# A change to a kernel

A Trainium2 kernel in raw Bass. Each change is traced through the code before it is run; then its result is given, and at the end why.

## The inputs

From the reference program:

~~~python
D_MODEL = 1024
BATCH = 1
SEQ = 256
DEPTH = 2
N_MIXERS = 2
PLE_DIM = 256
FFN_HIDDEN = ((8 * D_MODEL // 3 + 255) // 256) * 256
DA_HEADS = 8
DA_HEAD_DIM = D_MODEL // (2 * DA_HEADS)
Q_BLOCK = 128
NA_HEADS = 16
NA_HEAD_DIM = D_MODEL // NA_HEADS
GRID_W = 64
NA_KR = 8
NA_KC = 16
NORM_EPS = 1e-6
SUBLN_EPS = 1e-5
N_EVEN = (DEPTH + 1) // 2
N_ODD = DEPTH // 2
HEAD_DIM = 64
CONV_W = 3
A_W = D_MODEL // 2
B_W = D_MODEL - A_W
POOL_WINDOWS = (2, 4, 8, 16)
N_POOL = len(POOL_WINDOWS)
POOL_G = B_W // N_POOL
EV_IN_W = 3 * A_W + B_W
MIX_W = A_W + B_W
H_FOX = D_MODEL // (2 * HEAD_DIM)
H_MOBA = D_MODEL // (2 * HEAD_DIM)
H_ATT = H_FOX + H_MOBA
ATT_W = H_ATT * HEAD_DIM
OD_IN_W = 3 * ATT_W + H_FOX
ATTN_SCALE = HEAD_DIM ** -0.5
FOX_Q_BLOCK = 128
MOBA_BLOCK = 256
MOBA_TOPK = 3
MOBA_Q_CHUNK = 32
T5_BUCKETS = 32
T5_MAX_DIST = 128
FORGET_BIAS_INIT = 2.0
D_FF = 2816
RMS_EPS = 1e-6
_drawn_inputs = setup_inputs
def setup_inputs(seed=0):
    out = dict(first_inputs(seed))
    for name, value in second_inputs(seed + 1).items():
        if name != "x":
            out[name + "_2"] = value
    return out
def setup_inputs(seed=0):
    import zlib
    import numpy as np
    out = dict(_drawn_inputs(seed))
    spreads = {}
    factors = {'norm_ple': 5.121,
     'da_lambda_k1': 8.0,
     'da_lambda_q2': 8.0,
     'na_b_qkv': 3.552,
     'ffn_conv_b_2': 7.629}
    for name, (base, spread) in spreads.items():
        noise = np.random.default_rng([zlib.crc32(name.encode()), seed]).standard_normal(out[name].shape)
        drawn = base * np.exp(spread * noise) if base else spread * noise
        out[name] = jnp.asarray(drawn.astype(out[name].dtype))
    for name, factor in factors.items():
        out[name] = (out[name] * factor).astype(out[name].dtype)
    return out
~~~

## The kernel

This version passes the check below. Parts that the changes do not touch are left out, as marked.

~~~python
from contextlib import ExitStack
import numpy as np
import concourse.bass as bass
from concourse import mybir
F32 = mybir.dt.float32
F32R = mybir.dt.float32r
ALU = mybir.AluOpType
ACT = mybir.ActivationFunctionType
X = mybir.AxisListType.X
P = 128
D = 1024
S = 256
KT = D // P
TT = S // P
FFN = 2816
FT = FFN // P
HEADS = 16
PAIRS = HEADS // 2
DH = 64
# ... lines 20 to 23 left out
NEAR = 160
NEAR_AT = 96
RING = 3
# ... lines 27 to 30 left out
COL_CONV = (32, 32 + 3 * FT)
COL_CONVB = (32 + 6 * FT, 32 + 7 * FT)
COL_SUBLN = 32 + 8 * FT
# ... lines 34 to 38 left out
def make_plan():
    plan = []
    for layer in (0, 1):
        plan += [(f"v{layer}", "T", 4), (f"qk{layer}", "F", 8), (f"wo{layer}", "G", 4),
                 (f"ffn{layer}", "F", FT), (f"down{layer}", "D", 12),
                 (f"proj{layer}", "G", 1), (f"gate{layer}", "F", 4)]
    plan += [("ev", "F", 8), ("evout", "G", 4), ("ffn2", "F", FT), ("down2", "D", 12),
             ("v3", "T", 4), ("f3", "F", 1), ("qk3", "F", 8), ("wo3", "G", 4),
             ("ffn3", "F", FT), ("down3", "T", FT // 2)]
    start, at = {}, 0
    for name, kind, n in plan:
        start[name] = at
        at += n
    return plan, start, at
PLAN, START, NCHUNKS = make_plan()
# ... lines 54 to 58 left out
def width(c):
    for name, kind, n in PLAN:
        if START[name] <= c < START[name] + n:
            if name == "f3":
                return KT * F_W
            return 256 * D_TILES[(c - START[name]) % 3] if kind == "D" else CHUNK
FOURS = [name for name, _, _ in PLAN if name[:2] in ("wo", "v0", "v1", "v3") or name in ("evout", "down3")]
# ... lines 66 to 77 left out
UNITS = 2 * PAIRS
SC_BASE = (0, UNITS, 2 * UNITS)
TR_BASE = (0, PAIRS, PAIRS + UNITS)
PV_BASE = (0, PAIRS, 2 * PAIRS)
STEPS = 2 * (8 + 4)
MIX_BASE = {"wo0": 0, "wo1": 8, "evout": 16, "wo3": 19}
ATTENTIONS = (("qk0", "wo0", "v0"), ("qk1", "wo1", "v1"), ("qk3", "wo3", "v3"))
O_BUF, N_BUF = 0, 1
# ... lines 86 to 102 left out
def mixer_kernel(nc, w, cols, consts, evconst, out):
    with ExitStack() as ctx:
        def sb(name, shape, dt=F32, c=ctx):
            return c.enter_context(nc.sbuf_tensor(name, shape, dt))
# ... lines 107 to 113 left out
            xs = [sb(f"x{i}", [P, KT, 2, S], F32R, c) for i in range(2)]
        with ExitStack() as c:
            spare = [sb(f"spare{i}", [P, KT, 2, S], F32, c) for i in range(2)]
        ctx.enter_context(nc.sbuf_tensor("x_region", [P, 2 * KT * 2 * S], F32))
        with ExitStack() as c:
            nab = sb("nab", [P, HEADS, TT * NEAR], F32, c)
            nmask = sb("nmask", [P, TT * NEAR], F32, c)
        with ExitStack() as c:
            t5b = sb("t5b", [P, 8, 384], F32, c)
            fkey = sb("fkey", [P, 8, S], F32, c)
        with ExitStack() as c:
            dist = sb("dist", [P, TT * S], F32, c)
            onrm = sb("onrm", [P, TT, P], F32, c)
            osq = sb("osq", [P, TT, P], F32, c)
        ctx.enter_context(nc.sbuf_tensor("bias_region", [P, HEADS * 6 * GRID_W], F32))
        with ExitStack() as c:
            hid = sb("hid", [P, FT, 2, S], F32R, c)
            gu = sb("gu", [P, RING, 2, S], F32, c)
            acc = sb("acc", [P, RING, S], F32, c)
        with ExitStack() as c:
# ... lines 134 to 140 stand in the diff
        vbias = prob[:, 2:4, :].rearrange("p a b -> p (a b)")
        with ExitStack() as c:
            z = sb("z", [P, 12, S], F32, c)
            pool = sb("pool", [P, 3, 4, 16 + S], F32, c)
            cval = sb("cval", [P, 4, S], F32, c)
# ... lines 146 to 152 stand in the diff
        rst = sb("rst", [P, S])
        ones = sb("ones", [P, P])
        col = sb("col", [P, NCOLS])
        gcol = sb("gcol", [P, 88])
        gmid = sb("gmid", [P, KT])
        gsc = sb("gsc", [P, KT])
        cst = sb("cst", [P, NCONST])
        lamv = sb("lamv", [P, 4, DH])
        tiny = sb("tiny", [P, 16])
        nmax = sb("nmax", [P, UNITS, TT])
        sums = sb("sums", [P, UNITS, TT])
        rsum = sb("rsum", [P, UNITS, TT])
        ostat = sb("ostat", [P, 3, PAIRS, TT])
        half = sb("half", [P, 16])
        fquery = sb("fquery", [P, TT, 8])
        fsum = sb("fsum", [P, 8])
        ps = ctx.enter_context(nc.psum_tensor("ps", [P, 8, 512], F32))
        x0_in = [sem(f"x0_in{p}") for p in range(4)]
        w0_in = [sem(f"w0_in{a}") for a in range(4)]
        w1_in = [sem(f"w1_in{a}") for a in range(2)]
# ... lines 173 to 233 left out
        probT_ok = sem("probT_ok")
        pv_out = sem("pv_out")
# ... lines 236 to 239 left out
        mix_hi = sem("mix_hi")
        mix_lo = sem("mix_lo")
# ... lines 242 to 271 left out
        def bank(b):
            return ps[:, b, :]
# ... lines 274 to 291 left out
        def scaled_pair(p):
            return probT[:, p % 2, :].rearrange("p (k t) -> p k t", k=2)
# ... lines 294 to 296 left out
        def chunk_sources(name, i):
# ... lines 298 to 301 left out
            if KIND[name] == "D":
# ... lines 303 to 311 left out
                r = W[:, col0:col0 + 256].rearrange("(k p) n -> p k n", p=P)
                return [r[:, 0:4, :], r[:, 4:8, :]]
            row = 256 * (EVOUT_ORDER[i] if name in ("evout", "wo3") else i)
            r = W[row:row + 256, :].rearrange("(k p) n -> p k n", p=P)
            return [r[:, 0:1, :], r[:, 1:2, :]]
        def x_source(p):
            return w["x"][2 * p * P:(2 * p + 2) * P, :].rearrange("(k p) t -> p k t", p=P)
        def first_piece(t, q):
            if q < 4:
                return t[:, 0, 512 * q:512 * (q + 1)]
            return t[:, 1, D * (q - 4):D * (q - 3)]
        def chunk_slots(name, i):
            c = START[name] + i
            if KIND[name] in "TG":
                return [slot2(raw, c)[:, a:a + 1, :] for a in range(2)]
            s8 = slot8(raw, c, F_W if name == "f3" else 256)
            n = D_TILES[i % 3] if KIND[name] == "D" else KT
            return [s8[:, 0:n // 2, :], s8[:, n // 2:n, :]]
        EV_ORDER = (6, 7, 2, 3, 4, 5, 0, 1)
        EVOUT_ORDER = (2, 3, 0, 1)
        def qk_tile(name, i):
# ... lines 333 to 338 stand in the diff
            return (turn, jj - n) if jj >= n else (turn - 1, jj - n + RING)
        def ffn_chunks(engine, body):
            for jj in range(RING):
                body(0, jj)
            with engine.Fori(1, FT // RING) as turn:
                for jj in range(RING):
                    body(turn, jj)
            body(FT // RING, 0)
        gfin = spare[0][:, 0:2, :, :].rearrange("p a b t -> p (a b t)")
        def fsq(q):
            return spare[0][:, 4 + q, :, :].rearrange("p b t -> p (b t)")
        def hg_part(q):
            return spare[1][:, q, :, :].rearrange("p b t -> p (b t)")
        def y_part(q):
            return spare[1][:, 4 + q, :, :].rearrange("p b t -> p (b t)")
        def final_rstd(t):
            return fsum[:, 6 + t:7 + t]
        def gu_gate(i):
            return gu[:, i % RING, :, :].rearrange("p a b -> p (a b)")
        block = ctx.enter_context(nc.Block())
        @block.sync
        def _(sp):
# ... lines 361 to 368 left out
            for a in range(4):
                cs = slice((a % 2) * 512, (a % 2 + 1) * 512)
# ... lines 371 to 413 left out
        def _(gp):
# ... lines 415 to 423 left out
            nc.gpsimd.tensor_scalar(gsc[:], fin, D ** -0.5, None, ALU.mult).then_inc(gmid_ok, 1)
# ... lines 425 to 444 left out
            for layer in range(2):
                if layer == 0:
                    for j in range(PAIRS):
# ... lines 448 to 506 left out
        def _(ac):
# ... lines 508 to 512 left out
            def split(c, turn=0):
# ... lines 514 to 519 left out
                nc.scalar.copy(whi[:, c % RING, 0:n], raw[:, c % RING, 0:n]).then_inc(w_hi, 1)
            def split_first(q):
                ac.wait_ge(w0_in[q] if q < 4 else w1_in[q - 4], 16)
                nc.scalar.copy(first_piece(whi, q), first_piece(raw, q)
                               ).then_inc(w_hi if q in (3, 5) else first_hi, 1)
            def split_third():
                ac.wait_ge(w_in[2], 32)
                for kk in range(2):
                    nc.scalar.copy(slot2(whi, 2)[:, kk, :], slot2(raw, 2)[:, kk, :]
# ... lines 529 to 532 left out
            def split_p(layer):
                praw, phi, _ = p_parts(layer)
                ac.wait_ge(p_in, 16 * (layer + 1))
                nc.scalar.copy(phi, praw).then_inc(p_hi, 1)
# ... lines 537 to 542 left out
            def take_x(name, p):
                h_ready(name, p)
                if name == "mix1":
# ... lines 546 to 549 left out
                    nc.scalar.copy(xs[XBUF[name]][:, 2 * p:2 * p + 2, 0, :],
# ... lines 551 to 555 left out
            def squares(name, p):
# ... lines 557 to 564 left out
                nc.scalar.activation(square_tile(p), hpair(p), ACT.Square, scale=D ** -0.5
                                     ).then_inc(sq_ok, 1)
            def pair(name, p):
# ... lines 568 to 574 left out
            def scaled_hi(a, p0):
                for p in range(p0, p0 + 2):
                    ac.wait_ge(xn_ok, 4 * a + p + 1)
                    nc.scalar.copy(xs[N_BUF][:, 2 * p:2 * p + 2, 0, :], scaled_pair(p)
                                   ).then_inc(xn_hi, 1)
            def copy_out(name, i):
                c, at = START[name] + i, qk_tile(name, i)
                ac.wait_ge(w_used, c + 1)
                scale = 0.125 if i % 2 == 0 else 1.0
                if name == "qk0":
                    dst = qkT[:, at:at + 2, :].rearrange("p f t -> p (f t)")
# ... lines 586 to 589 left out
                if name == "qk3":
                    nc.scalar.activation(qkT[:, at:at + 2, :], ps[:, b0:b0 + 2, S:2 * S], ACT.Copy,
                                         scale=scale).then_inc(qk_half, 1)
                    return
                if i == 0:
                    ac.wait_ge(cst_ok, 1)
                for f in range(2):
                    ins = nc.scalar.activation(qkT[:, at + f, :], bank(b0 + f)[:, S:2 * S],
                                               ACT.Identity, bias=pcol(COL_BQK + at + f),
                                               scale=scale)
                ins.then_inc(qk_half, 1)
            def attention(a):
                base, units = SC_BASE[a], UNITS
                qk, wo, _ = ATTENTIONS[a]
                ob = xs[O_BUF]
                def exps(u):
                    ac.wait_ge(max_ok, base + u + 1)
                    for t in range(TT):
                        off, n = span(a, t)
                        ins = nc.scalar.activation(prob[:, u % 4, off:off + n],
                                                   prob[:, u % 4, off:off + n], ACT.Exp,
                                                   bias=nmax[:, u, t:t + 1],
                                                   accum_out=sums[:, u, t:t + 1])
                    ins.then_inc(exp_ok, 1)
# ... lines 614 to 623 stand in the diff
                        ins = nc.scalar.activation(osq[:, t, :], bank(7)[:, t * P:(t + 1) * P],
                                                   ACT.Square, accum_out=ostat[:, 0, j, t:t + 1])
                    ins.then_inc(o_sq, 1)
                def take_o(j):
                    if a == 0:
                        if j == 0:
                            ac.wait_ge(cst_ok, 1)
                        ac.wait_ge(o_tr, j + 1)
                        nc.scalar.activation(ob[:, j, 0, :], bank(7)[:, S:2 * S], ACT.Copy,
# ... lines 633 to 639 stand in the diff
                    if s % 2 == 0:
                        if a == 0 and s >= 8:
                            take_o(j - 2)
                        if a and 0 <= j - 1 < PAIRS:
                            take_T(2 * j - 1)
                        if 0 <= j < PAIRS:
                            exps(2 * j)
                        if a == 0 and 0 <= j - 1 < PAIRS:
                            take_T(j - 1)
# ... lines 649 to 656 stand in the diff
                            take_T(2 * j)
                        if s < 16:
                            copy_out(qk, s // 2)
                        if s < STEPS - 3:
                            split(START[qk] + s // 2 + RING)
                    if s == (STEPS - 2 if a else STEPS - 3):
                        split(last(wo) - 1 + RING)
            def ffn(layer):
                name = f"ffn{layer}"
                conv = layer >= 2
                c0, base = START[name], FT * layer
                def value(jj):
                    return acc[:, jj:jj + 1, :] if conv else gu[:, jj:jj + 1, 0, :]
                def hi(turn, jj):
                    j = RING * turn + jj
                    ac.wait_ge(mul_ok, base + 1 + j)
                    nc.scalar.copy(hid[:, bass.ds(j, 1), 0, :], value(jj)).then_inc(hid_hi, 1)
                def silu(turn, jj):
                    j = RING * turn + jj
                    if conv:
                        ac.wait_ge(conv_ok, FT * (layer - 2) + 1 + j)
                        at = acc[:, jj, :]
                    else:
                        ac.wait_ge(gu_ok, base + 1 + j)
                        at = gu[:, jj, 0, :]
                    nc.scalar.activation(at, at, ACT.Silu).then_inc(silu_ok, 1)
                def chunk(turn, jj):
# ... lines 684 to 686 left out
                    if conv:
# ... lines 688 to 690 left out
                        nc.scalar.copy(gu[:, jj, :, :], ps[:, b0:b0 + 2, S:2 * S]
# ... lines 692 to 708 left out
                    nc.scalar.copy(gu[:, jj, :, :], ps[:, b0:b0 + 2, S:2 * S]
# ... lines 710 to 715 left out
                if conv:
                    silu(FT // RING, 0)
                    hi(FT // RING - 1, RING - 1)
                hi(FT // RING, 0)
            def down(layer, name):
                for i in range(12):
                    if i % 3 == 2:
                        pair(name, i // 3)
                    split(START[f"down{layer}"] + i + RING)
            def final():
                for q in range(4):
# ... lines 727 to 730 left out
                    nc.scalar.activation(fsq(q), bank(q), ACT.Square, scale=D ** -0.5,
# ... lines 732 to 740 left out
            nc.scalar.copy(sums[:, 0, :], ones[:, 0:TT])
# ... lines 742 to 761 left out
            for layer in range(2):
                wo, gate = f"wo{layer}", f"gate{layer}"
# ... lines 764 to 777 left out
                for p in range(4):
                    pair(f"ffn{layer}", p)
                split(last(wo) + RING)
# ... lines 781 to 787 left out
                for i in range(4):
# ... lines 789 to 794 left out
                    if i < 3:
                        split(START[gate] + i + RING)
                        pair(target, i)
# ... lines 798 to 812 left out
            nc.scalar.copy(eb[:, 0:4, 0, :], ya[:]).then_inc(mix_hi, 1)
            splits("evout", 1)
            for p in range(4):
                pair("ffn2", p)
# ... lines 817 to 834 left out
            for p in range(4):
                pair("ffn3", p)
# ... lines 837 to 841 left out
        def _(ve):
# ... lines 843 to 855 left out
            def half_split(c, part):
                ve.wait_ge(w_hi, c + 1)
                n = width(c) // 2
                cs = slice(part * n, (part + 1) * n)
# ... lines 860 to 863 left out
            def split_first(q):
                if q < 2:
                    ve.wait_ge(piece_hi, q + 1)
                elif q in (3, 5):
# ... lines 868 to 890 left out
            def lo_x(name, p):
                n, x = NORM[name], xs[XBUF[name]]
                if name == "mix1":
                    pair = slice(2 * p, 2 * p + 2)
                    ve.wait_ge(x_hi, 8 * n + 2 * p + 2)
                    nc.vector.tensor_tensor(x[:, pair, 1, :], xg[:, pair, :],
                                            x[:, pair, 0, :].bitcast(F32), ALU.subtract
# ... lines 898 to 1025 left out
            def lambdas():
                ve.wait_ge(lam_in, 16)
                for i in range(2):
                    ins = nc.vector.tensor_tensor_reduce(
                        out=onrm[:, 0, i * DH:(i + 1) * DH], in0=lamv[:, 2 * i, :],
# ... lines 1031 to 1062 left out
            def attention(a):
                base, units = SC_BASE[a], UNITS
                qk, wo, _ = ATTENTIONS[a]
                ob = xs[O_BUF]
                def near(row):
                    return row.rearrange("p (t k) -> p t k", t=TT)[:, :, 0:NEAR]
                def bias_max(u):
# ... lines 1070 to 1073 left out
                    elif u >= 4:
# ... lines 1075 to 1082 left out
                    elif a == 1:
# ... lines 1084 to 1103 left out
                    if a < 2:
                        rows = near(pr) if a else pr.rearrange("p (t k) -> p t k", t=TT)
                        ins = nc.vector.tensor_reduce(nmax[:, u, :], rows, X, ALU.max, negate=True)
# ... lines 1107 to 1135 left out
                    else:
                        for t in range(TT):
                            off, n = span(a, t)
                            pr = prob[:, u % 4, off:off + n]
                            ins = nc.vector.tensor_scalar(pr, pr, rsum[:, u, t:t + 1], None,
                                                          ALU.mult)
                    ins.then_inc(prob_ok, 1)
                def norm_o(j):
                    ve.wait_ge(o_rstd, j + 1)
                    if j:
                        ve.wait_ge(o_tr, j)
                    for t in range(TT):
                        ins = nc.vector.tensor_scalar(onrm[:, t, :], bank(7)[:, t * P:(t + 1) * P],
                                                      ostat[:, 2, j, t:t + 1], None, ALU.mult)
                    ins.then_inc(o_norm, 1)
                def lo_out(j):
                    ve.wait_ge(mix_hi, MIX_BASE[wo] + j + 1)
                    if a == 0:
                        ins = nc.vector.scalar_tensor_tensor(
                            out=ob[:, j, 1, :], in0=bank(7)[:, S:2 * S], scalar=pcol(COL_SUBLN),
# ... lines 1156 to 1162 stand in the diff
                    ve.wait_ge(v_ok, 4 * a + 4)
                    nc.vector.memset(prob[:, :, NEAR:S], 0.0)
                if a == 0:
                    ve.wait_ge(lam_exp, 1)
                    link(nc.vector.tensor_tensor(tiny[:, 5:6], tiny[:, 3:4], tiny[:, 2:3],
                                                 ALU.subtract))
                    link(nc.vector.tensor_scalar(tiny[:, 4:5], tiny[:, 5:6], -LAM_INIT, None,
                                                 ALU.add))
                def add_halves(i):
                    ve.wait_ge(qk_half, 8 * (a - 1) + i + 1)
                    at, b0 = qk_tile(qk, i), 2 * (i % 2)
                    dst = qkT[:, at:at + 2, :]
                    nc.vector.scalar_tensor_tensor(
                        out=dst, in0=ps[:, b0:b0 + 2, 0:S], scalar=0.125 if i % 2 == 0 else 1.0,
                        in1=dst, op0=ALU.mult, op1=ALU.add).then_inc(copied, 1)
                for s in range(STEPS):
                    j = (s - 4) // 2
                    if s % 2 == 0:
                        if 0 <= j < PAIRS:
                            bias_max(2 * j)
                            bias_max(2 * j + 1)
                        if a == 0 and s >= 8:
                            lo_out(j - 2)
                        continue
# ... lines 1187 to 1194 stand in the diff
                        add_halves(s // 2)
                        if s > 1:
                            half_split(START[qk] + s // 2 - 1 + RING, 1)
                    elif 3 <= s < STEPS - 1:
                        split(START[qk] + s // 2 - 1 + RING)
                    if a == 0 and 0 <= j < PAIRS:
                        normalise(2 * j)
                        normalise(2 * j + 1)
                    if a == 0 and 0 <= j - 1 < PAIRS:
                        norm_o(j - 1)
            def ffn(layer):
                name = f"ffn{layer}"
                conv = layer >= 2
                c0, base = START[name], FT * layer
                def value(jj):
                    return acc[:, jj:jj + 1, :] if conv else gu[:, jj:jj + 1, 0, :]
                def lo(turn, jj):
                    j = RING * turn + jj
                    ve.wait_ge(hid_hi, base + 1 + j)
                    nc.vector.tensor_tensor(hid[:, bass.ds(j, 1), 1, :], value(jj),
                                            hid[:, bass.ds(j, 1), 0, :].bitcast(F32), ALU.subtract
                                            ).then_inc(hid_lo, 1)
                def mul(turn, jj):
                    j = RING * turn + jj
                    ve.wait_ge(silu_ok, base + 1 + j)
                    at = acc[:, jj, :] if conv else gu[:, jj, 0, :]
                    nc.vector.tensor_tensor(at, at, gu[:, jj, 1, :], ALU.mult).then_inc(mul_ok, 1)
                def taps(turn, jj):
# ... lines 1223 to 1225 left out
                    a, n = acc[:, jj, :], FT * (layer - 2) + 1 + j
# ... lines 1227 to 1234 left out
                def chunk(turn, jj):
# ... lines 1236 to 1239 left out
                    n = FT * layer + 1 + j
# ... lines 1241 to 1267 left out
                if conv:
                    taps(FT // RING, 0)
                mul(FT // RING, 0)
                lo(FT // RING - 1, RING - 1)
                lo(FT // RING, 0)
# ... lines 1273 to 1307 left out
            for layer in range(2):
                wo, gate = f"wo{layer}", f"gate{layer}"
                values(layer)
                attention(layer)
                updates(wo, WO_BANKS[wo], f"ffn{layer}")
# ... lines 1313 to 1353 left out
            def pooling():
                link(nc.vector.memset(pool[:, :, :, 0:16], 0.0))
                at = 0
                for level in range(4):
                    n, to = 1 << level, 2 if at == 1 else 1
                    link(nc.vector.tensor_tensor(pool[:, to, level:4, 16:16 + S],
                                                 pool[:, at, level:4, 16:16 + S],
                                                 pool[:, at, level:4, 16 - n:16 - n + S], ALU.add))
                    at = to
# ... lines 1363 to 1379 left out
            def pool_lo(g0):
                ve.wait_ge(mix_hi, MIX_BASE["evout"] + 1 + g0 // 2)
# ... lines 1382 to 1386 left out
                ins.then_inc(mix_lo, 1)
# ... lines 1388 to 1422 left out
            ve.wait_ge(mix_hi, MIX_BASE["evout"] + 3)
            nc.vector.tensor_tensor(eb[:, 0:4, 1, :], ya[:], eb[:, 0:4, 0, :].bitcast(F32),
                                    ALU.subtract).then_inc(mix_lo, 1)
# ... lines 1426 to 1474 left out
        def _(pe):
            mm = nc.tensor.matmul
            def x_ready(name, k):
                pe.wait_ge(x_lo, 8 * NORM[name] + k + 1)
            def sum_squares(name):
                n = NORM[name]
                if n == MID:
                    pe.wait_ge(both_ok, 1)
                    for a, src in enumerate((ssum[:, 0, :], cval[:, 0, :])):
                        for t in range(TT):
                            ins = mm(bank(SS)[:, 2 * a + t:2 * a + t + 1], src[:, t * P:(t + 1) * P],
# ... lines 1486 to 1491 left out
                for t in range(TT):
                    ins = mm(bank(SS)[:, t:t + 1], ssum[:, int(name == "mix1"), t * P:(t + 1) * P],
# ... lines 1494 to 1496 left out
            def spread_r(name):
# ... lines 1498 to 1501 left out
                for s in range(spreads_of(n)):
                    at = 0 if s else S
                    for t in range(TT):
                        ins = nc.tensor.transpose(bank(SS)[:, at + t * P:at + (t + 1) * P],
                                                  sq[:, s, t * P:(t + 1) * P], ident)
                ins.then_inc(r_out, 1)
            def three(dst, hi, lo, x, start, stop):
                mm(dst, hi, x[:, 0, :], start=start, stop=False)
                mm(dst, hi, x[:, 1, :], start=False, stop=False)
                return mm(dst, lo, x[:, 0, :], start=False, stop=stop)
            def times_hi(dst, hi, x, start, stop):
                return mm(dst, hi, x.rearrange("p a t -> p (a t)"), start=start, stop=stop)
            def times_lo(dst, lo, x):
                return mm(dst[:, 0:S], lo, x[:, 0, :], start=False, stop=False)
            def f_both(b, c, x, ready):
                hi, lo = slot8(whi, c), slot8(wlo, c)
                pe.wait_ge(w_lo, c + 1)
                for k in range(KT):
                    ready(k)
                    for f in range(2):
                        cs = slice(f * P, (f + 1) * P)
# ... lines 1523 to 1525 left out
            def f_tile(b, c, f, x, between=None, turn=0):
                hi, lo = slot8(whi, c), slot8(wlo, c)
                pe.wait_ge(w_lo, c + 1 + RING * turn)
                dst, cs = bank(b)[:, f * S:(f + 1) * S], slice(f * P, (f + 1) * P)
# ... lines 1530 to 1536 left out
            def f_chunk(b, c, name, fresh=False, turn=0, middle=None):
# ... lines 1538 to 1546 left out
                for k in range(KT):
                    x_ready(name, k)
                    for f in range(2):
                        cs = slice(f * P, (f + 1) * P)
# ... lines 1551 to 1553 left out
            def f_pair(banks, c, name):
                x = xs[XBUF[name]]
                for k0, k1 in ((0, 4), (4, 6), (6, KT)):
                    for i in range(2):
                        hi, lo = slot8(whi, c + i), slot8(wlo, c + i)
                        pe.wait_ge(w_lo, c + i + 1)
                        for k in range(k0, k1):
                            x_ready(name, k)
                            for f in range(2):
                                cs = slice(f * P, (f + 1) * P)
# ... lines 1564 to 1568 left out
            def wide_both(banks, c, x, ready):
                hi, lo = slot8(whi, c), slot8(wlo, c)
                pe.wait_ge(w_lo, c + 1)
                def by_hi(k, f):
                    return mm(bank(banks[f]), hi[:, k, f * P:(f + 1) * P],
                              x[:, k, :, :].rearrange("p a t -> p (a t)"),
                              start=k == 0, stop=k == KT - 1)
                def by_lo(k, f):
                    return mm(bank(banks[f])[:, 0:S], lo[:, k, f * P:(f + 1) * P], x[:, k, 0, :],
# ... lines 1578 to 1584 left out
            def wide_tile(b, c, f, x, between):
                hi, lo = slot8(whi, c), slot8(wlo, c)
                pe.wait_ge(w_lo, c + 1)
                dst, cs = bank(b), slice(f * P, (f + 1) * P)
                def by_hi(k):
                    return mm(dst, hi[:, k, cs], x[:, k, :, :].rearrange("p a t -> p (a t)"),
                              start=k == 0, stop=k == KT - 1)
                def by_lo(k):
                    return mm(dst[:, 0:S], lo[:, k, cs], x[:, k, 0, :], start=False, stop=False)
# ... lines 1594 to 1602 left out
            def wide_chunk(banks, c, x, nk, fresh=None, turn=0, start=True, stop=True,
# ... lines 1604 to 1606 left out
                cols = [slice(f * P, (f + 1) * P) for f in range(2)]
# ... lines 1608 to 1634 left out
            def g_tile(banks, c, kk, d, x, start, stop):
                hi, lo = slot2(whi, c), slot2(wlo, c)
                ds = slice(d * P, (d + 1) * P)
# ... lines 1638 to 1650 left out
            def g_last(name, banks, x, ds, between=None):
                c = last(name)
                pe.wait_ge(w_lo, c + 1)
                for d in ds:
# ... lines 1655 to 1660 left out
                    elif d % 2 == 1:
                        ins.then_inc(part_out, 1)
            def g_row(name, banks, kk, x, between):
                c = last(name)
                pe.wait_ge(w_lo, c + 1)
                for d in range(KT):
# ... lines 1667 to 1671 left out
                    elif kk == 1 and d % 2 == 1:
                        ins.then_inc(part_out, 1)
            def first_chunk(x, hi, lo, v_banks):
                def product(part, weights, kk, n, start):
                    cs = slice(n * 512, (n + 1) * 512)
                    for t in range(TT):
                        ins = mm(bank(v_banks[2 * t + n]), x[:, kk, part, t * P:(t + 1) * P],
                                 weights[:, kk, cs], start=start, stop=False)
                    return ins
                for kk in range(2):
                    pe.wait_ge(x_hi, kk + 1)
                    for n in range(2):
                        if kk == 0:
                            pe.wait_ge(piece_hi, n + 1)
                        elif n == 0:
# ... lines 1687 to 1702 left out
            def t_op(name, xname):
# ... lines 1704 to 1707 left out
                for i in range(4):
# ... lines 1709 to 1712 left out
                    def piece(kk, t, n):
                        k = 2 * i + kk
                        ts, cs = slice(t * P, (t + 1) * P), slice(n * 512, (n + 1) * 512)
                        dst, end = bank(v_banks[2 * t + n]), k == KT - 1
                        mm(dst, x[:, k, 0, ts], hi[:, kk, cs], start=(k == 0), stop=False)
                        mm(dst, x[:, k, 0, ts], lo[:, kk, cs], start=False, stop=False)
                        return mm(dst, x[:, k, 1, ts], hi[:, kk, cs], start=False, stop=end)
# ... lines 1720 to 1750 left out
            def ffn(layer):
                name = f"ffn{layer}"
                c0 = START[name]
                def chunk(turn, jj):
                    first = isinstance(turn, int) and turn == 0
                    fresh = first and jj == 0
                    if not first:
                        pe.wait_ge(sum_ok, FT * layer + 1 + jj + RING * (turn - 1))
                    elif jj:
# ... lines 1760 to 1768 left out
            def down(layer, name):
                base = FT * layer
                for i in range(12):
# ... lines 1772 to 1774 left out
                    if part == 0 and g < 3:
                        pe.wait_ge(sum_ok, base + FT - 2 + g)
# ... lines 1777 to 1782 left out
            def down_t():
                n_chunks = COUNT["down3"]
                for i in range(n_chunks):
# ... lines 1786 to 1788 left out
                    pe.wait_ge(hid_lo, 3 * FT + 2 * i + 2)
                    def piece(kk, t, n):
                        f = 2 * i + kk
                        ts, cs = slice(t * P, (t + 1) * P), slice(n * 512, (n + 1) * 512)
                        dst, end = bank(2 * t + n), f == FT - 1
                        mm(dst, hid[:, f, 0, ts], hi[:, kk, cs], start=False, stop=False)
                        mm(dst, hid[:, f, 0, ts], lo[:, kk, cs], start=False, stop=False)
                        return mm(dst, hid[:, f, 1, ts], hi[:, kk, cs], start=False, stop=end)
# ... lines 1797 to 1808 left out
            def attention(a):
                base, units = SC_BASE[a], UNITS
                qk, wo, _ = ATTENTIONS[a]
                x, ob = xs[N_BUF], xs[O_BUF]
                def scores(j):
                    if j % 2 == 0:
                        pe.wait_ge(copied, COPY_BASE[qk] + j + 2)
                    if j:
                        pe.wait_ge(sc_free, base + 2 * j)
                    at = pair_at(a, j)
                    for t in range(TT):
                        off, n = span(a, t)
                        ts = slice(t * P, (t + 1) * P)
                        for m in range(2):
                            rows = slice(DH * m, DH * (m + 1))
                            k0 = NEAR_AT * t if a == 1 else 0
                            ins = mm(bank(4 + m)[:, off:off + n], qkT[rows, at, ts],
                                     qkT[rows, 8 + at, k0:k0 + n], start=True, stop=True)
                            if t == 1:
                                ins.then_inc(sc_out, 1)
                def transposes(u):
                    k = TR_BASE[a] + u
                    pe.wait_ge(prob_ok, k + 1)
                    if k >= 1:
                        pe.wait_ge(probT_ok, k)
                    src = prob[:, (2 * u if a == 0 else u) % 4, :]
                    for kt in range(TT):
                        for t in range(TT):
                            off, n = span(a, t)
                            if a == 1:
                                off = NEAR * t
                            elif kt * P >= n:
                                continue
                            ins = nc.tensor.transpose(bank(6)[:, tcol(a, kt, t):
                                                              tcol(a, kt, t) + P],
                                                      src[:, off + kt * P:off + (kt + 1) * P],
                                                      ident)
                    ins.then_inc(prob_tr, 1)
                def times_v(j):
                    b = bank(7)
                    if a == 0:
                        pe.wait_ge(probT_ok, j + 1)
                        if j:
                            pe.wait_ge(mix_lo, j)
                        pt = probT[:, j % 2, :]
                        for t in range(TT):
                            for kt in range(TT):
                                ins = mm(b[:, t * P:(t + 1) * P],
                                         pt[:, tcol(a, kt, t):tcol(a, kt, t) + P],
                                         v[:, kt, j * P:(j + 1) * P], start=(kt == 0),
# ... lines 1859 to 1866 stand in the diff
                                q1 = q0 + NEAR
                            else:
                                q0, q1 = P * kt, S
# ... lines 1870 to 1877 stand in the diff
                    ins.then_inc(pv_out, 1)
                def o_transposes(j):
                    pe.wait_ge(o_norm, j + 1)
                    for t in range(TT):
                        ins = nc.tensor.transpose(bank(7)[:, S + t * P:S + (t + 1) * P],
                                                  onrm[:, t, :], ident)
# ... lines 1884 to 1903 stand in the diff
                    j = (s - 4) // 2
                    between = lambda: halfway(s)
                    if s == 2 and a:
                        pe.wait_ge(v_ok, 4 * a + 2)
                    if s == 4:
                        pe.wait_ge(v_ok, 4 * (a + 1))
                        if a == 0:
                            pe.wait_ge(const_in, 32)
                    if a == 0 and s % 2 == 0 and 0 <= j < PAIRS and j % 2:
                        scores(j)
                    if s < 16:
                        i = s // 2
                        if a:
                            if s % 2 == 0 and i >= 2:
                                pe.wait_ge(copied, COPY_BASE[qk] + i - 1)
                            if a == 1 and s == 0:
                                wide_both((0, 1), START[qk], x,
                                          lambda k: pe.wait_ge(xn_lo, 4 * a + k // 2 + 1))
                            elif a == 2 or s > 1:
                                wide_tile(2 * (i % 2) + s % 2, START[qk] + i, s % 2, x, between)
                            continue
# ... lines 1925 to 1929 left out
                        elif s > 1:
                            f_tile(QK_BANKS[i % 3], START[qk] + i, s % 2, x, between)
                    else:
# ... lines 1933 to 1935 left out
                        pe.wait_ge(mix_lo, MIX_BASE[wo] + min(2 * i + kk + 1 + (a > 0 and i == 3), 8))
                        at = pair_at(a, 2 * i)
                        if i == 3 and a == 0:
                            g_row(wo, WO_BANKS[wo], kk, ob[:, at + kk, :, :], between)
                        elif i < 3:
                            g_piece(wo, WO_BANKS[wo], i, kk, ob[:, at + kk, :, :], between,
                                    last_copy if s == 16 else None)
                        else:
                            g_last(wo, WO_BANKS[wo], [ob[:, at, :, :], ob[:, at + 1, :, :]],
                                   range(4 * kk, 4 * kk + 4), between)
                    if s % 2 == 0 and 0 <= j - 1 < PAIRS:
# ... lines 1947 to 1949 left out
            for _ in range(14):
                mm(bank(0)[:, 0:P], ones[:], ones[:], start=True, stop=True)
# ... lines 1952 to 1975 left out
            for i in range(2, COUNT["ev"]):
# ... lines 1977 to 1984 left out
                if i == 5:
                    pe.wait_ge(copied, COPY_BASE["ev"] + 4)
                    pe.wait_ge(ev_in, 32)
                    for g in range(4):
                        pe.wait_ge(pool_ok, min(g, 1) + 1)
                        mm(bank(EVOUT_BANKS[g])[:, 0:S], pw[:, g, :],
# ... lines 1991 to 1993 left out
            for i in range(3):
                pe.wait_ge(mix_lo, MIX_BASE["evout"] + (2, 2, 3)[i])
# ... lines 1996 to 2012 left out
            pe.wait_ge(sum_ok, 4 * FT - 1)
            for k in range(KT):
                for t in range(TT):
                    mm(bank(2 * t + k // 4)[:, (k % 4) * P:(k % 4 + 1) * P],
# ... lines 2017 to 2023 left out
def tcol(a, kt, t):
    if a == 1:
        return NEAR * kt + t * P
    return kt * S + t * P if a < 2 or kt == 0 else S
# ... lines 2028 to 2035 left out
    return (np.broadcast_to(a, (P, TT, NEAR)) for a in places)
def constants():
# ... lines 2038 to 2050 left out
    inv = np.broadcast_to(inv[None], (P, 4, S)).copy()
# ... lines 2052 to 2062 left out
def kernel(**inputs):
# ... lines 2064 to 2078 left out
    w_f = np.zeros((D, F_W), np.float32)
    w_f[:, 0:8] = i["od_w_in_2"][0, :, 3072:]
    arrays = {
# ... lines 2082 to 2089 left out
        "lam": np.stack([i[f"da_lambda_{n}"][0] for n in ("q1", "k1", "q2", "k2")]),
# ... lines 2091 to 2107 left out
    out = nc.dram_tensor("out", (S, D), F32, kind="ExternalOutput").ap()
    for layer, (qkv, wo) in enumerate((("da_w_qkv", "da_w_o"), ("na_w_qkv", "na_w_o"))):
        w[f"qk{layer}"], w[f"v{layer}"] = w[qkv], w[qkv][:, 2048:3072]
        w[f"wo{layer}"] = w[wo]
# ... lines 2112 to 2123 left out
    return r.results[0]["out"].reshape(1, S, D)
~~~

## The check

Each version is built for the chip and then run in the instruction-level simulator with its race detector on. The run must end, and the outputs must be finite and agree with the reference within bounds. A version can fail by a data race, a semaphore race, a deadlock, NaN or inf, wrong values, a read of memory that it has not written, or a refusal by the build. The simulator fills memory that was never written with NaN and refuses most reads of bytes that still belong to an earlier tile.

## Change 1, to the kernel above

~~~diff
--- before.py
+++ after.py
@@ -134,7 +134,7 @@
             qkT = sb("qkT", [P, 16, S], F32, c)
             v = sb("v", [P, TT, D], F32, c)
             prob = sb("prob", [P, 4, TT * S], F32, c)
-            probT = sb("probT", [P, 2, TT * S], F32, c)
+            probT = sb("probT", [P, 4, TT * S], F32, c)
             fbias = sb("fbias", [P, 8, 384], F32, c)
             frow = sb("frow", [8, S], F32, c)
         xg = qkT[:, 8:16, :]
@@ -146,7 +146,7 @@
             ya = sb("ya", [P, 4, S], F32, c)
             pw = sb("pw", [P, 4, P], F32, c)
             icnt = sb("icnt", [P, 4, S], F32, c)
-        region = max(2 * FT * S + 3 * RING * S, 16 * S + TT * D + 6 * TT * S + 8 * 384 + S)
+        region = max(2 * FT * S + 3 * RING * S, 16 * S + TT * D + 8 * TT * S + 8 * 384 + S)
         ctx.enter_context(nc.sbuf_tensor("mix_region", [P, region], F32))
         sq = sb("sq", [P, 2, 2 * S])
         ssum = sb("ssum", [P, 2, 2 * S])
@@ -333,6 +333,12 @@
             return 8 * (i % 2) + (2 * (i // 2) + (4 if name == "qk3" else 0)) % PAIRS
         def pair_at(a, j):
             return (j + 4) % PAIRS if a == 2 else j
+        def pv_half(j):
+            return bank(7)[:, S * (j % 2):S * (j % 2 + 1)]
+        def with_values(j):
+            if j == PAIRS:
+                return (PAIRS - 2, PAIRS - 1)
+            return (j - 2,) if 0 <= j - 2 < PAIRS - 2 else ()
         def earlier(turn, jj, n):
             if isinstance(turn, int) and RING * turn + jj < n:
                 return None
@@ -614,10 +620,13 @@
                 def take_T(u):
                     k = TR_BASE[a] + u
                     ac.wait_ge(prob_tr, k + 1)
-                    if k >= 2:
-                        ac.wait_ge(pv_out, k - 1 if a == 0 else PV_BASE[a] + u // 2)
+                    if a:
+                        ac.wait_ge(pv_out, PV_BASE[a] + max(u // 2 - 1, 0))
+                    elif k >= 2:
+                        ac.wait_ge(pv_out, k - 1)
                     n = (512, S + NEAR, 384)[a]
-                    nc.scalar.copy(probT[:, k % 2, 0:n], bank(6)[:, 0:n]).then_inc(probT_ok, 1)
+                    nc.scalar.copy(probT[:, k % (4 if a else 2), 0:n], bank(6)[:, 0:n]
+                                   ).then_inc(probT_ok, 1)
                 def square_o(j):
                     ac.wait_ge(pv_out, j + 1)
                     for t in range(TT):
@@ -633,7 +642,7 @@
                                              scale=pcol(COL_SUBLN)).then_inc(mix_hi, 1)
                     else:
                         ac.wait_ge(pv_out, PV_BASE[a] + j + 1)
-                        nc.scalar.copy(ob[:, pair_at(a, j), 0, :], bank(7)[:, 0:S]
+                        nc.scalar.copy(ob[:, pair_at(a, j), 0, :], pv_half(j)
                                        ).then_inc(mix_hi, 1)
                 for s in range(STEPS):
                     j = (s - 4) // 2
@@ -649,8 +658,9 @@
                         if 0 <= j < PAIRS:
                             exps(2 * j + 1)
                     else:
-                        if a and 0 <= j - 1 < PAIRS:
-                            take_o(j - 1)
+                        if a:
+                            for pair in with_values(j):
+                                take_o(pair)
                         if a == 0 and 0 <= j - 1 < PAIRS:
                             square_o(j - 1)
                         if a and 0 <= j < PAIRS:
@@ -1156,7 +1166,7 @@
                             in1=ob[:, j, 0, :].bitcast(F32), op0=ALU.mult, op1=ALU.subtract)
                     else:
                         at = pair_at(a, j)
-                        ins = nc.vector.tensor_tensor(ob[:, at, 1, :], bank(7)[:, 0:S],
+                        ins = nc.vector.tensor_tensor(ob[:, at, 1, :], pv_half(j),
                                                       ob[:, at, 0, :].bitcast(F32), ALU.subtract)
                     ins.then_inc(mix_lo, 1)
                 if a == 1:
@@ -1187,8 +1197,9 @@
                     if a and 0 <= j < PAIRS:
                         normalise(2 * j)
                         normalise(2 * j + 1)
-                    if a and 0 <= j - 1 < PAIRS:
-                        lo_out(j - 1)
+                    if a:
+                        for pair in with_values(j):
+                            lo_out(pair)
                     if a and s < 16:
                         if s > 1:
                             half_split(START[qk] + s // 2 - 1 + RING, 0)
@@ -1859,8 +1870,8 @@
                                          stop=(kt == TT - 1))
                     else:
                         pe.wait_ge(probT_ok, TR_BASE[a] + 2 * j + 2)
-                        if j:
-                            pe.wait_ge(mix_lo, MIX_BASE[wo] + j)
+                        if j >= 2:
+                            pe.wait_ge(mix_lo, MIX_BASE[wo] + j - 1)
                         for kt in range(TT):
                             if a == 1:
                                 q0, at = NEAR_AT * kt, S * kt
@@ -1870,8 +1881,8 @@
                                 at = tcol(a, kt, kt)
                             for m in range(2):
                                 u = 2 * pair_at(a, j) + m
-                                rows, pt = slice(DH * m, DH * (m + 1)), probT[:, m, :]
-                                ins = mm(b[rows, q0:q1], v[:, kt, u * DH:(u + 1) * DH],
+                                rows, pt = slice(DH * m, DH * (m + 1)), probT[:, (2 * j + m) % 4, :]
+                                ins = mm(pv_half(j)[rows, q0:q1], v[:, kt, u * DH:(u + 1) * DH],
                                          pt[:, at:at + q1 - q0],
                                          start=(kt == 0), stop=(kt == TT - 1),
                                          skip_group_check=a == 1)
@@ -1884,20 +1895,24 @@
                     ins.then_inc(o_tr, 1)
                 def halfway(s):
                     j = (s - 4) // 2
-                    if s % 2 == 0 and 0 <= j < PAIRS and (a or j % 2 == 0):
+                    if a:
+                        if s % 2 == 0 and 0 <= j - 2 < PAIRS - 1:
+                            times_v(j - 2)
+                        if s % 2 == 0 and 0 <= j < PAIRS:
+                            scores(j)
+                        if s % 2 == 0 and 0 <= j - 1 < PAIRS:
+                            transposes(2 * j - 1)
+                        if s % 2 == 1 and j == PAIRS:
+                            times_v(PAIRS - 1)
+                        if s % 2 == 1 and 0 <= j < PAIRS:
+                            transposes(2 * j)
+                        return
+                    if s % 2 == 0 and 0 <= j < PAIRS and j % 2 == 0:
                         scores(j)
-                    if a == 0:
-                        if s % 2 == 0 and s >= 8:
-                            o_transposes(j - 2)
-                        if s % 2 == 1 and 0 <= j - 1 < PAIRS:
-                            times_v(j - 1)
-                    elif s % 2 == 1 and 0 <= j <= PAIRS:
-                        if j:
-                            times_v(j - 1)
-                        if j < PAIRS:
-                            transposes(2 * j)
-                    elif s % 2 == 0 and 0 <= j - 1 < PAIRS:
-                        transposes(2 * j - 1)
+                    if s % 2 == 0 and s >= 8:
+                        o_transposes(j - 2)
+                    if s % 2 == 1 and 0 <= j - 1 < PAIRS:
+                        times_v(j - 1)
                 def last_copy():
                     pe.wait_ge(copied, COPY_BASE[qk] + 8)
                 for s in range(STEPS):
~~~

### Trace

1. The hunks, in order.
- `probT` goes from 2 to 4 rows of 512 floats, and `fbias` and `frow` move up with it.
- `region` uses `8 * TT * S` in place of `6 * TT * S`.
- New helpers: `pv_half(j)` selects a 256-column half of bank 7, and `with_values(j)` selects which pairs are evacuated.
- ScalarE `take_T`: new `pv_out` wait, slot `k % 4` for a = 1, 2.
- ScalarE `take_o`: reads `pv_half(j)` and is called through `with_values`.
- VectorE `lo_out`: the same two alterations.
- TensorE `times_v`: waits for `mix_lo` one pair less, reads slot `(2 * j + m) % 4`, writes `pv_half(j)`.
- TensorE `halfway`: `times_v` moves to even steps for a = 1, 2, except pair 7. Layer 0 keeps its order.

2. Does the layout fit? Attention: 4096 (`qkT`) + 2048 (`v`) + 2048 (`prob`) + 2048 (`probT`) + 3072 (`fbias`) + 256 (`frow`) = 13568 floats. Feed-forward: 11264 + 1536 + 768 = 13568. The region formula gives max(13568, 4096 + 2048 + 4096 + 3072 + 256 = 13568) = 13568. The size was already 13568 because of the first argument, so SBUF does not grow.

3. Do the moved buffers meet a live owner? New `probT` rows 2 and 3 occupy floats 9216 to 10240, formerly the start of `fbias`. They share bytes with `hid` (0 to 11264) and `icnt` (8896 to 9920). `fbias` is now 10240 to 13312 and `frow` 13312 to 13568, over `gu` and `acc`. The feed-forward and attention phases alternate through the residual and norm. The `hid` reads are TensorE matmuls issued before the transposes that release `take_T`, and the Trainium skill states that matmuls complete in program order. The writers of `fbias` and `frow` are in left-out lines; nothing printed shows a clash.

4. Slots of `probT`. `TR_BASE` is (0, 8, 24), so k % 4 equals u % 4 for a = 1 and 2. Pair j reads slots `(2j + m) % 4`: pair 0 slots 0, 1; pair 1 slots 2, 3; pair 7 slots 2, 3 (units 14, 15). These match. `take_T(u)` overwrites unit u-4, read by `times_v(u // 2 - 2)`. It waits for `pv_out >= PV_BASE + u//2 - 1`; for u = 4 that is one completed pair, pair 0. For u = 15 it is six, pairs 0 to 5, and slot 3 was pair 5's. Exact.

5. Can the new order deadlock? For a = 1:
- s = 8 (j = 2): TensorE runs `times_v(0)`, `scores(2)`, `transposes(3)`. `times_v(0)` needs `take_T(1)`, which ScalarE issues at s = 6.
- s = 9: ScalarE `take_o(0)`, VectorE `lo_out(0)`.
- s = 12: `times_v(2)` needs `mix_lo >= base + 1`, that is `lo_out(0)` of s = 9.
- s = 18: `times_v(5)`. s = 20: `times_v(6)` and `transposes(15)`. ScalarE `take_T(15)` at s = 20 wants six pairs, already run.
- s = 21: `times_v(7)` wants `mix_lo >= base + 6`, which is `lo_out(5)` of s = 19. `with_values(8)` then gives pairs 6 and 7.
The expression `min(2 * i + kk + 1 + ..., 8)` wants at most 6 at s = 21 if i counts from s = 16 (its definition is left out). At s = 22 it wants 8, supplied at s = 21. No cycle appears.

6. Are the accumulation bits still right? The a = 1 product writes columns 0:160 with `start`, then 96:256 without. `start` clears the bits of the whole 2 KiB bank on the written quadrants, so in the new upper half columns 96:160 add and 160:256 overwrite. The rows of m = 0 and m = 1 lie in separate quadrants. The other half belongs to a finished group, and its data is kept when its bits are cleared. For a = 2, kt = 1 adds on 128:256. The values hold if the accesses are apart in time.

7. Is a half overwritten before its readers finish? `times_v(j)` waits for `mix_lo >= MIX_BASE + j - 1`, so `lo_out(j - 2)` is done, and it in turn waited for `mix_hi` of `take_o(j - 2)`. The same bytes are ordered.

8. What about the other half of the same bank? `pv_half` puts both halves in `bank(7)`. The old wait `mix_lo >= MIX_BASE[wo] + j` held `times_v(j)` until `lo_out(j - 1)` had finished. The new one stops one pair short. Some other chain could still order `times_v(j)` after the reads of pair j-1. Take j = 3, a = 1:
- `times_v(3)` is at s = 14; `take_o(2)` and `lo_out(2)` are at s = 13.
- `probT_ok >= 8 + 8` comes from `take_T(7)`, ScalarE s = 12, before `take_o(2)`.
- `mix_lo >= base + 2` is `lo_out(1)`, s = 11.
- `copied >= base + 6` (i = 7, i - 1) is `add_halves(5)`, VectorE s = 11.
- `transposes(8)` at s = 13 wants `prob_ok` for unit 8, whose `normalise(8)` VectorE issues before `lo_out(2)`, and `probT_ok` for unit 7.
- `scores(5)` at s = 14 comes after `times_v(3)`.
None reaches `take_o(2)` or `lo_out(2)`. TensorE may write bank 7 columns 256:512 while ScalarE or VectorE reads columns 0:256 on the same partitions.

9. The last trips are tighter. `times_v(6)` completes at s = 20. ScalarE meets `take_o(6)` only at s = 21, and TensorE runs `times_v(7)` at s = 21 after `mix_lo >= base + 6`, that is pair 5. So evacuation of pair 6 and the product of pair 7 are unordered. Then `take_o(7)` waits only for `pv_out` of pair 7, while `lo_out(6)` waits only for `mix_hi` of pair 6. A ScalarE read and a VectorE read of bank 7 are unordered as well.

10. Does disjointness of columns excuse this? The Trainium skill's PSUM page says that two engines on one bank and quadrant collide even at disjoint columns, reads against reads included, that the chip does not stall, and that protection goes by bank and quadrant. All operands here span partitions 0 to 127 or 64-row parts, so the quadrants coincide. Layer 0 uses both halves of bank 7 too, but its `times_v` keeps `pe.wait_ge(mix_lo, j)`, ordering the write of 0:S behind the read of S:2S.

11. Remaining places. The loop name `pair` in `attention` hides the outer `pair` only inside functions whose printed lines do not call it. `scaled_pair` keeps rows 0 and 1. New operands are PSUM reads by ScalarE and VectorE with one PSUM input each, which is legal.

12. Weighing: space, slots, counts, accumulation and liveness hold. The one fault is the ping-pong inside a single bank: from j = 1 in attention 1, `times_v(j)` has no order against `take_o(j - 1)` and `lo_out(j - 1)`. Actual overlap depends on timing, most likely at pairs 6 and 7, but the missing order exists on every schedule. The forecast is a PSUM bank conflict, with a pass remaining possible if the detector compares only bytes.

Verdict before the run: it fails with a data race (chance of passing: 30 in 100).

### Result

The version failed with a data race.

~~~text
PsumBankConflict: PSUM bank conflict (core 0): PE WRITE(ps) and the earlier Activation READ(ps) both use PSUM bank 7, partitions 0-31, and nothing orders them: the earlier instruction is Activation instruction #310 and engine PE is only synchronized with Activation instructions through #307.
Prior Instruction I-1355 : ACT TensorCopy wait:S[pv_out]>=9 out=[dt.float32r@x0_set:[[4096, 128], [1, 256]]] in=[dt.float32@ps_set+3584:[[4096, 128], [1, 256]]]  update:S[mix_hi]++1
Current Instruction I-6953 :  PE Matmult wait:S[probT_ok]>=12 out=[dt.float32@ps_set+3840:[[4096, 64], [1, 160]]] in=[dt.float32@probT_set+1024:[[2048, 128], [1, 160]], dt.float32@v_set+128:[[2048, 128], [1, 64]]] start_tensor_calc=True stop_tensor_calc=False tile_size=(128, 64) tile_position=(0, 0) 
  Fi
~~~

## Trying a fix

Step 8 found it. `pv_out` >= 9 is `take_o(0)` of attention 1; offset 3840, `probT` slot 2 and `probT_ok` >= 12 are `times_v(1)`. The shortened `mix_lo` wait is at fault. `times_v(j)` must wait for `lo_out(j - 1)`, which also closes step 9's pairs. The message is cut at its end.

~~~diff
--- before.py
+++ after.py
@@ -1871,6 +1871,6 @@
                     else:
                         pe.wait_ge(probT_ok, TR_BASE[a] + 2 * j + 2)
-                        if j >= 2:
-                            pe.wait_ge(mix_lo, MIX_BASE[wo] + j - 1)
+                        if j:
+                            pe.wait_ge(mix_lo, MIX_BASE[wo] + j)
                         for kt in range(TT):
                             if a == 1:
~~~

The wait covers `lo_out(j - 1)`, which itself waited for `take_o(j - 1)`, so both reads precede the next write. `take_o(j)` waits for that write, which orders the two readers too. Liveness holds: `times_v(6)` at s = 20 needs `lo_out(5)` of s = 19, and `times_v(7)` at s = 21 needs only pair 6, evacuated before pair 7. The moved buffers' writers in left-out lines remain the main risk, a small one. Chance of passing: 88 in 100.

The patched version passed the check.

The pass confirms that the patch cures the fault and that no second fault stood behind it in this check; the patched version was not run on a chip. The deeper `probT` and the later `times_v` remain. Given up is the product of one pair running beside the evacuation of the pair before it, so the two halves of `pv_half` no longer loosen any wait. The forecast's doubt about left-out writers did not come true.

## Why change 1 failed

The deciding rule, from the Trainium skill's PSUM page and the message, is that two engines must be ordered per bank and 32-partition quadrant, even at disjoint columns. Before the change, `if j:` with `MIX_BASE[wo] + j` gave that order in attentions 1 and 2. It held each product back until the previous pair's evacuation by both engines had ended.

A chip would be harmed whenever the accesses overlap: the page measures error 1004 and wrong reads for this pairing. Not run.

The trace in hindsight. The forecast was right. Steps 8 to 10 decided it and hold. Step 8 works j = 3; the reported pair is j = 1, which step 12 includes with "from j = 1".

Step 3 is incomplete in "over `gu` and `acc`": `fbias` at 10240 to 13312 also covers `hid` up to 11264. False there is "The `hid` reads are TensorE matmuls", since VectorE's `lo` reads `hid` too. The writers of `fbias` and `frow` are left out, as is the `i` of step 5.

The doubt in step 12 about a detector that "compares only bytes" is settled. The second unordered pair of step 9, `take_o(7)` against `lo_out(6)`, is ordered in the patched version: `times_v(7)` waits for `lo_out(6)`.

To carry over. When an accumulator is split into two halves so that a wait can be loosened by one turn, check whether both halves share a PSUM bank and quadrant. If they do, accesses by two different engines must still be ordered across the halves, reads against reads included. Here that means that the next write must come after both engines' reads of the other half.
